# A change to a kernel

A Trainium2 kernel in raw Bass. Each change is traced through the code before it is run; then its result is given, and at the end why.

## The inputs

From the reference program:

~~~python
D_MODEL = 1024
BATCH = 1
SEQ = 1024
DEPTH = 2
DEC_BATCH = 1
DEC_SEQ = 512
PAST_LEN = 128
GRID_W = 64
NA_HEADS = 8
NA_HEAD_DIM = 64
NA_WIN_ROWS = 8
NA_WIN_COLS = 16
NA_W = NA_HEADS * NA_HEAD_DIM
CONV_CH = 512
CONV_WIDTH = 31
MLA_HEADS = 8
MLA_NOPE = 64
MLA_ROPE = 32
MLA_V = 64
Q_LORA = 256
KV_LORA = 128
ROPE_THETA = 10000.0
ATTN_BLOCK = 128
MLA_W = MLA_HEADS * MLA_V
FNET_GROUPS = 4
FNET_GROUP_DIM = 128
FNET_W = FNET_GROUPS * FNET_GROUP_DIM
PLE_DIM = 256
EPS = 1e-6
N_EVEN = (DEPTH + 1) // 2
N_ODD = DEPTH // 2
EVEN_SPLITS = (NA_W, NA_W, NA_W, NA_W, CONV_CH, CONV_CH, CONV_CH)
ODD_SPLITS = (Q_LORA, KV_LORA, MLA_ROPE, MLA_W, FNET_W, FNET_W)
EVEN_IN = sum(EVEN_SPLITS)
ODD_IN = sum(ODD_SPLITS)
kernel_name = "hybrid_natten_conformer_mla_fnet_encoder"
_drawn_inputs = setup_inputs
def setup_inputs(seed: int = 0) -> dict:
    key = jax.random.key(seed)
    ks = jax.random.split(key, 24)
    f32 = jnp.float32
    def nrm(k, shape, fan_in):
        return jax.random.normal(k, shape, f32) * (fan_in ** -0.5)
    def gain(k, shape):
        return 1.0 + 0.02 * jax.random.normal(k, shape, f32)
    return {
        "x_prompt": jax.random.normal(ks[0], (BATCH, SEQ, D_MODEL), f32),
        "x_sample": jax.random.normal(ks[1], (DEC_BATCH, DEC_SEQ, D_MODEL), f32),
        "p_prompt": jax.random.normal(ks[2], (DEPTH, BATCH, SEQ, PLE_DIM), f32),
        "p_sample": jax.random.normal(ks[3], (DEPTH, DEC_BATCH, DEC_SEQ, PLE_DIM), f32),
        "g_pre": gain(ks[4], (DEPTH, D_MODEL)),
        "g_post": gain(ks[5], (DEPTH, D_MODEL)),
        "w_ple": nrm(ks[6], (DEPTH, PLE_DIM, D_MODEL), PLE_DIM),
        "w_ple_gate": nrm(ks[7], (DEPTH, D_MODEL, D_MODEL), D_MODEL),
        "w_in_e": nrm(ks[8], (N_EVEN, D_MODEL, EVEN_IN), D_MODEL),
        "rpb": 0.1 * jax.random.normal(ks[9], (N_EVEN, NA_HEADS, 2 * NA_WIN_ROWS - 1, 2 * NA_WIN_COLS - 1), f32),
        "dw_w": nrm(ks[10], (N_EVEN, CONV_WIDTH, CONV_CH), CONV_WIDTH),
        "dw_b": 0.02 * jax.random.normal(ks[11], (N_EVEN, CONV_CH), f32),
        "cln_g": gain(ks[12], (N_EVEN, CONV_CH)),
        "cln_b": 0.02 * jax.random.normal(ks[13], (N_EVEN, CONV_CH), f32),
        "w_out_e": nrm(ks[14], (N_EVEN, NA_W + CONV_CH, D_MODEL), NA_W + CONV_CH),
        "w_in_o": nrm(ks[15], (N_ODD, D_MODEL, ODD_IN), D_MODEL),
        "q_norm_g": gain(ks[16], (N_ODD, Q_LORA)),
        "kv_norm_g": gain(ks[17], (N_ODD, KV_LORA)),
        "w_uq": nrm(ks[18], (N_ODD, Q_LORA, MLA_HEADS * (MLA_NOPE + MLA_ROPE)), Q_LORA),
        "w_ukv": nrm(ks[19], (N_ODD, KV_LORA, MLA_HEADS * (MLA_NOPE + MLA_V)), KV_LORA),
        "w_out_o": nrm(ks[20], (N_ODD, MLA_W + FNET_W, D_MODEL), MLA_W + FNET_W),
    }
def setup_inputs(seed=0):
    import zlib
    import numpy as np
    out = dict(_drawn_inputs(seed))
    spreads = {}
    factors = {'g_post': 2.951,
     'rpb': 3.265,
     'cln_g': 3.467,
     'cln_b': 3.714,
     'q_norm_g': 8.0,
     'kv_norm_g': 8.0}
    for name, (base, spread) in spreads.items():
        noise = np.random.default_rng([zlib.crc32(name.encode()), seed]).standard_normal(out[name].shape)
        drawn = base * np.exp(spread * noise) if base else spread * noise
        out[name] = __import__('jax').numpy.asarray(drawn.astype(out[name].dtype))
    for name, factor in factors.items():
        out[name] = (out[name] * factor).astype(out[name].dtype)
    return out
~~~

## The kernel

This version passes the check below. Parts that the changes do not touch are left out, as marked.

~~~python
import math
from contextlib import ExitStack
import concourse.bass as bass
from concourse import mybir
import numpy as np
F32 = mybir.dt.float32
F32R = mybir.dt.float32r
ALU = mybir.AluOpType
ACT = mybir.ActivationFunctionType
AX = mybir.AxisListType
P = 128
D = 1024
SEQS = (1024, 512)
TOK = sum(SEQS)
# ... lines 15 to 19 left out
DH = 64
ROPE = 32
# ... lines 22 to 38 left out
class Ctx:
# ... lines 40 to 54 left out
    def sem(self, name):
        s = self.nc.alloc_semaphore(name=name)
        self.sems.append(s)
        return s
# ... lines 59 to 83 left out
    def sb(self, name, shape, dt=F32):
        return self.stack.enter_context(self.nc.sbuf_tensor(name, shape, dt))
# ... lines 86 to 93 left out
    def sb(self, name, shape, dt=F32):
        off = -(-self.at // 32) * 32
        self.at = off + 4 * math.prod(shape[1:])
        return self.nc.alloc_sbuf_tensor_at(name, list(shape), dt, offset=off)
# ... lines 98 to 109 left out
    hi = g.W[0][:, pair % 2, off:off + QCOLS]
    lo = g.W[1][:, pair % 2, off:off + QCOLS]
# ... lines 112 to 167 left out
def in_even(g, na, os):
    nc = g.nc
    names = ["u0", "u1", "q", "v", "k", "ga", "gb"]
    sb = g.region(g.after_rows).sb
# ... lines 172 to 198 left out
    ps = st.enter_context(nc.psum_tensor("ie_ps", [P, 6, HALF], F32))
    ps_n = st.enter_context(nc.psum_tensor("ie_ps_n", [P, 2, HALF], F32))
# ... lines 201 to 275 left out
    def _(sp):
# ... lines 277 to 287 left out
        for t in range(4):
            load_x(t)
            if t == 1:
                sp.dma_start(g.ident[:], g.c_ident).then_inc(ident_in, 16)
# ... lines 292 to 378 left out
    def _(act):
# ... lines 380 to 402 left out
        for u, kd in enumerate(kinds):
# ... lines 404 to 427 left out
            else:
# ... lines 429 to 431 left out
                dst = stage_hi[:, s % 4].bitcast(F32) if kd == "v" else stage_hi[:, s % 4]
                act.activation(by_tile(n, dst), from_rows(n, ps[:, u % 6]), ACT.Copy, scale=SCALE[n]).then_inc(ev_act, 1)
    @g.cur.vector
    def _(dve):
# ... lines 436 to 486 left out
        def low_unit(u):
# ... lines 488 to 491 left out
            dst, src = by_tile(n, stage[:, sl]), from_rows(n, ps[:, u % 6])
# ... lines 493 to 534 left out
    def _(pe):
        def conv_rows(t):
# ... lines 537 to 539 left out
            for c in range(4):
                tr = pe.transpose(ps_n[:, t % 2, c * P:(c + 1) * P], cin[:, t % 2, c * P:(c + 1) * P], g.ident[:])
            tr.then_inc(conv_t, 1)
        def turn_group(v):
# ... lines 544 to 547 left out
            for j in range(4):
                tr = pe.transpose(turned_at(v)[:, j * P:(j + 1) * P], x_at(4 * b + j)[:, k * P:(k + 1) * P], g.ident[:])
            tr.then_inc(htr, 1)
# ... lines 551 to 562 left out
        for i, n in enumerate(names):
            project(g, pe, n, n[0] in "uqk", U_FIRST if i == 0 else U_ORDER if i == 1 else FM_ORDER, ps, 12 * i, before, mm_done, 6,
                    step=step if i == 0 else None)
    st.close()
# ... lines 567 to 573 stand in the diff
    def __getitem__(self, name):
        return self.sems[name]
    def give(self, eng, *names):
        for n in names:
            if self.CREDIT[n]:
                eng.sem_inc(self[n], self.CREDIT[n])
    def wait(self, eng, name, count):
        eng.wait_ge(self[name], count + self.CREDIT[name])
J = 2 * NT
DRAIN = 10
def pair_loop(eng, body, drain=None):
    body(0, range(J), lambda i: 0 <= i < J)
    with eng.Fori(1, HEADS // 2) as pair:
        body(pair * 2, range(J), lambda i: True)
    for step in range(J, J + DRAIN):
# ... lines 589 to 612 stand in the diff
W0 = (0, 8, 24, 32)
COLTYPE = (0, 1, 1, 2)
NA_T = 12
NA_U = 6
# ... lines 617 to 620 left out
class EvenHeads:
    def __init__(self, g):
# ... lines 623 to 625 left out
        self.T = e[:, 1536:3840].rearrange("p (b a k) -> p b a k", b=2, a=3)
        self.v_raw = e[:, 3840:5376].rearrange("p (w d) -> p w d", d=DH)
        self.rowm = e[:, 5376:6144].rearrange("p (b k) -> p b k", b=2)
        self.K = g.W[0][:, 1, 0:TOK]
# ... lines 630 to 638 stand in the diff
    def load_first_rows(self, sp):
        self.load_rows(sp, 0)
        sp.dma_start(self.rowm.rearrange("p b k -> p (b k)"), self.g.c_rowm).then_inc(self.rowm_in, 16)
# ... lines 642 to 648 stand in the diff
        load_head(self.g, sp, 0, self.K, self.Q1, self.Q2, self.qk_in)
    def clear_first(self, dve, mm_done, used):
        dve.wait_ge(mm_done, used)
        for q in (self.Q2, self.odd_Q2):
            dve.memset(q.bitcast(F32), 0.0).then_inc(self.zeroed, 1)
    def first_table(self, pool):
        pool.wait_ge(self.xt_in, 16)
        pool.wait_ge(self.rowm_in, 16)
        for b in range(2):
            row_masked(pool, self.T[:, b], self.xt, self.rowm, b).then_inc(self.tabled, 1)
# ... lines 659 to 663 left out
def row_masked(pool, dst, xt, rowm, b):
    return pool.tensor_tensor(dst, xt[:, :, P * (1 - b):P * (4 - b)],
                              rowm[:, b].rearrange("p (a k) -> p a k", a=1).broadcast_to([P, 3, 384]), ALU.add)
def natten(g, even, rows, os):
    nc = g.nc
    with ExitStack() as st:
        region = g.region(g.base)
        sb = lambda name, shape, dt=F32: region.sb("na_" + name, shape, dt)
# ... lines 672 to 678 stand in the diff
        vraw = sb("v_raw", [P, 24, P])
        V = sb("v", [P, 2, 24, P], F32R)
        S = sb("s", [P, 3, 384])
        mins, tick = sb("min", [P, 3]), sb("tick", [P, 3])
        sums, rinv = sb("sums", [P, NA_U, 2]), sb("rinv", [P, 2, 2])
        PT = [sb("pt_hi", [P, 2, 6, P], F32R), sb("pt_lo", [P, 2, 6, P], F32R)]
        pv_sb = sb("pv", [P, 2, 256])
        out = sb("out", [P, 2, NT, P])
        ps_s = st.enter_context(nc.psum_tensor("na_ps_s", [P, 2, HALF], F32))
        ps_t = st.enter_context(nc.psum_tensor("na_ps_t", [P, 2, 2, HALF], F32))
        ps_pv = st.enter_context(nc.psum_tensor("na_ps_pv", [P, HALF], F32))
        ps_back = st.enter_context(nc.psum_tensor("na_ps_back", [P, HALF], F32))
# ... lines 691 to 702 stand in the diff
        def chunks(u):
            return 3 if prompt(u) else 2
        @g.block("natten").sync
        def _(sp):
            def load_qk(h):
                if h >= 2:
                    sp.wait_ge(scored, NA_T * (h - 1))
                load_head(g, sp, h, K[h % 2], Q1[h % 2], Q2[h % 2], qk_in[h % 2])
            def load_xt(h):
# ... lines 712 to 714 left out
                sp.dma_start(xt[h % 2].rearrange("p a k -> p (a k)"), g.xt3[h]).then_inc(xt_in[h % 2], 16)
            def load_v(hp):
# ... lines 717 to 719 left out
                for w in range(4):
                    sp.dma_start(vraw[:, 6 * w:6 * w + 6, cols],
                                 g.v.rearrange("c r b d -> (c r) b d")[4 * W0[w]:4 * W0[w] + P, :, hp * P:(hp + 1) * P][:, :, cols]).then_inc(v_in, 16)
            def store(hp):
                sp.wait_ge(normed, 2 * NA_U * (hp + 1))
                for b in range(NB):
                    sp.dma_start(g.attn[0].rearrange("(b r m c) d -> b c r m d", b=NB, r=8, m=4)[b, :, :, :, hp * P:(hp + 1) * P],
                                 out[:, hp % 2, 4 * b:4 * b + 4]).then_inc(attn_out[hp % 2], 16)
# ... lines 728 to 754 left out
            for i in range(2):
                sp.wait_ge(attn_out[i], 16 * NB * HEADS // 4)
        @g.cur.gpsimd
        def _(pool):
            def table(h):
                s = h % 2
                pool.wait_ge(xt_in[s], 16 * (h // 2 + 1))
                if h >= 2:
                    pool.wait_ge(minned, NA_T * (h - 1))
                for b in range(2):
                    row_masked(pool, T[s][:, b], xt[s], rowm, b).then_inc(tabled, 1)
            def split_v(h):
                s = h % 2
                raw = vraw[:, :, s * DH:s * DH + DH] if h else even.v_raw
                if h == 0:
                    pool.wait_ge(even.v_in, 64)
                    pool.wait_ge(*projected)
                else:
                    pool.wait_ge(v_in, 64 * (h // 2 + 1))
                if h >= 2:
                    pool.wait_ge(weighed, NA_U * (h - 1))
# ... lines 776 to 794 left out
        def _(pe):
            def scores(j):
                h, i = j // NA_T, j % NA_T
                s, (b, cb), n = h % 2, NA_TILE[i], NA_KEYS[i]
                if i == 0:
                    pe.wait_ge(qk_in[s], QK_IN * (h // 2 + 1))
# ... lines 801 to 806 left out
                dst = ps_s[:, j % 2, 0:P * n].rearrange("p (r k) -> p r k", k=P)
                pe.matmul(dst, Q1[s][:, q:q + P], keys, start=True, stop=False)
                pe.matmul(dst, Q2[s][:, q:q + P], keys, start=False, stop=True).then_inc(scored, 1)
            def turn(j):
# ... lines 811 to 816 left out
                for c in range(chunks(u)):
                    tr = pe.transpose(ps_t[:, u % 2, a, c * P:(c + 1) * P], S[:, j % 3, c * P:(c + 1) * P], g.ident[:])
                tr.then_inc(turned, 1)
            def weigh(u):
# ... lines 821 to 826 left out
                if u >= 1:
                    pe.wait_ge(copied, u)
                else:
                    pe.wait_ge(*g.in_even_normed)
                if prompt(u):
                    both = ps_pv[:, 0:256].rearrange("p (a q) -> p a q", a=2)
# ... lines 833 to 835 left out
                    for part in range(2):
                        pe.matmul(ps_pv[:, 0:P], v(cw, 0), PT[part][:, u % 2, 0], start=False, stop=False, skip_group_check=True)
                        mm = pe.matmul(ps_pv[:, P:2 * P], v(cw, 3), PT[part][:, u % 2, 5], start=False, stop=part == 1, skip_group_check=True)
                else:
                    for a in range(2):
                        for part in range(2):
                            for c in range(2):
                                mm = pe.matmul(ps_pv[:, a * P:(a + 1) * P], v(2 * i + a, 4 + c), PT[part][:, u % 2, 2 * a + c],
                                               start=a + part + c == 0, stop=part + c == 2, skip_group_check=True)
# ... lines 845 to 857 stand in the diff
                        scores(2 * u + a)
                    if 0 <= u - 1 < NPAIRS:
                        turn(2 * (u - 1) + a)
                if 0 <= u - 3 < NPAIRS:
# ... lines 862 to 865 left out
        def _(act):
            def exp(j):
                act.wait_ge(minned, j + 1)
                n = P * NA_KEYS[j % NA_T]
                act.activation(S[:, j % 3, 0:n], S[:, j % 3, 0:n], ACT.Exp, bias=mins[:, j % 3:j % 3 + 1], scale=-1.0,
                               accum_out=sums[:, j // 2 % NA_U, j % 2:j % 2 + 1]).then_inc(exped, 1)
            def high(u):
                act.wait_ge(turned, 2 * u + 2)
                if u >= 2:
                    act.wait_ge(weighed, u - 1)
                n = chunks(u) * P
                act.copy(PT[0][:, u % 2, 0:2 * chunks(u)].rearrange("p (a c) k -> p a (c k)", a=2), ps_t[:, u % 2, :, 0:n]).then_inc(hi, 1)
            def copy(u):
                act.wait_ge(weighed, u + 1)
                if u >= 2:
                    act.wait_ge(back, u - 1)
                act.copy(pv_sb[:, u % 2], ps_pv[:, 0:256]).then_inc(copied, 1)
# ... lines 883 to 891 left out
        def _(dve):
            def minimum(j):
                h, i = j // NA_T, j % NA_T
                s, (b, cb), n = h % 2, NA_TILE[i], NA_KEYS[i]
                if i == 0:
                    dve.wait_ge(xt_in[s], 16 * (h // 2 + 1))
# ... lines 898 to 907 left out
                at = lambda part: PT[part][:, u % 2, 0:2 * chunks(u)].rearrange("p (a c) k -> p a (c k)", a=2)
                dve.tensor_tensor(at(1), ps_t[:, u % 2, :, 0:n], at(0).bitcast(F32), ALU.subtract).then_inc(lo, 1)
            def norm(u):
                h, i = u // NA_U, u % NA_U
# ... lines 912 to 918 stand in the diff
                    for done in g.in_even_stored:
# ... lines 920 to 926 stand in the diff
                for a in range(2):
                    if u < NPAIRS:
                        minimum(2 * u + a)
                if 0 <= u - 2 < NPAIRS:
# ... lines 931 to 934 left out
def rows_turned(pe, src, dst, ident, n):
    for k in range(n):
        tr = pe.transpose(dst[:, k * P:(k + 1) * P], src[:, k * P:(k + 1) * P], ident)
    return tr
class OutRows:
# ... lines 940 to 944 left out
        before = len(g.sems)
        sem = lambda n: g.sem(f"op{l}_{n}")
        self.rows_in = [sem("rows_in0"), sem("rows_in1")]
        self.side_in = [sem(f"side_in{i}") for i in range(4)]
        self.hi, self.lo = sem("hi"), sem("lo")
# ... lines 950 to 955 left out
    def load_side(self, sp, t):
        if self.l:
            dst, src = self.side(t).rearrange("p (c t) -> p c t", c=4), self.g.dmix[:, :, t * P:(t + 1) * P].rearrange("c p t -> p c t")
        else:
            dst, src = self.side(t), tiles_of(self.g.gate_b, t)
        sp.dma_start(dst, src).then_inc(self.side_in[t % 4], 16)
# ... lines 962 to 996 left out
        sem = lambda n: g.sem(pre + n)
        self.w_in, self.w_split = sem("pw_in"), sem("pw_split")
        self.p_in, self.p_split, self.mm = [sem("pp_in0"), sem("pp_in1")], sem("pp_split"), sem("ple_mm")
# ... lines 1000 to 1008 left out
        hi, lo = self.w[c]
# ... lines 1010 to 1014 left out
        hi, lo = [x[:, u % 2] for x in self.p]
# ... lines 1016 to 1024 left out
def out_proj(g, l, rows, ple):
# ... lines 1026 to 1028 left out
    with ExitStack() as st:
        inb, rows_in, side_in, hi, lo = rows.inb, rows.rows_in, rows.side_in, rows.hi, rows.lo
        mix = g.region(rows.end).sb(pre + "mix", [P, 2, HALF])
        region = g.region(rows.end + 8 * D)
        sb = lambda name, shape, dt=F32: region.sb(pre + name, shape, dt)
# ... lines 1034 to 1037 left out
        ps = st.enter_context(nc.psum_tensor(pre + "ps", [P, 8, HALF], F32))
        sem = lambda n: g.sem(pre + n)
# ... lines 1040 to 1213 left out
        def _(pe):
# ... lines 1215 to 1224 left out
            def turn_side(t):
# ... lines 1226 to 1230 left out
                rows_turned(pe, rows.side(t), half_at("side", t), g.ident[:], 4).then_inc(turned, 1)
# ... lines 1232 to 1236 left out
            def turn_main(t):
# ... lines 1238 to 1240 left out
                rows_turned(pe, mix[:, t % 2], half_at("main", t), g.ident[:], 4).then_inc(turned, 1)
# ... lines 1242 to 1255 left out
            for step in range(NT + 2):
# ... lines 1257 to 1262 left out
                if step >= 2:
# ... lines 1264 to 1269 left out
                    rows_turned(pe, inb[:, t % 2, 2:4].rearrange("p a c -> p (a c)"), full_at(t), g.ident[:], 8).then_inc(turned, 1)
        g.end()
def gate(g, l, ple, od, spent):
    nc = g.nc
    pre = f"gt{l}_"
    dst = g.x2 if l == 0 else g.y
    with ExitStack() as st:
        region = g.region(OP_ROWS)
        sb = lambda name, shape, dt=F32: region.sb(pre + name, shape, dt)
# ... lines 1279 to 1286 left out
        ps = st.enter_context(nc.psum_tensor(pre + "ps", [P, 2, HALF], F32))
        ps_t = st.enter_context(nc.psum_tensor(pre + "ps_t", [P, 2, D], F32))
        sem = lambda n: g.sem(pre + n)
        rows_in, gpre_in, x2a_in = [sem(f"rows_in{i}") for i in range(3)], sem("gpre_in"), [sem("x2a_in0"), sem("x2a_in1")]
        mm_done, tanhed, x2_rows, squared, pooled = sem("mm"), sem("tanhed"), sem("x2_rows"), sem("squared"), sem("pooled")
        stored = [sem(f"stored{i}") for i in range(3)]
        h_rows, turned, copied = sem("h_rows"), sem("turned"), sem("copied")
# ... lines 1294 to 1475 left out
        self.L = [g.region(g.base + 30720 * i).sb(f"la_{n}_part", [P, 3, TOK], F32R) for i, n in enumerate(("hi", "lo"))]
# ... lines 1477 to 1485 left out
        self.S = {"S2": at(73728, "s2", 4, HTOK), "S4": at(86016, "s4", 4, HTOK), "S3": at(98304, "s3", 4, HTOK)}
# ... lines 1487 to 1492 left out
        sem = lambda n: g.nc.alloc_semaphore(name="io_" + n)
        self.hi, self.lo, self.mm = sem("hi"), sem("lo"), sem("mm")
# ... lines 1495 to 1527 left out
class OddSums:
# ... lines 1529 to 1552 left out
    def store(self, sp, s):
        group, k = divmod(s, 4)
        sp.wait_ge(self.summed, 4 * (s + 1))
        dst = self.g.odd_sums[group, :, :, k * HALF:(k + 1) * HALF].rearrange("t p c -> p t c")
# ... lines 1557 to 1560 left out
def in_odd(g, od):
# ... lines 1562 to 1567 left out
    ps = st.enter_context(nc.psum_tensor("io_ps", [P, 6, HALF], F32))
    ps_t = st.enter_context(nc.psum_tensor("io_ps_t", [P, 2, HALF], F32))
    junk = ps_t[:, 0]
    sem = lambda n: g.sem("io_" + n)
    copied, taken, tanhed, gated, squared, pooled, latent_ops = (
        sem("copied"), sem("taken"), sem("tanhed"), sem("gated"), sem("squared"), sem("pooled"), sem("latent_ops"))
    consts_in, turned, hi, kr_copied = sem("consts_in"), sem("turned"), sem("lat_hi"), sem("kr_copied")
    sums = {n: sem("sum_" + n) for n in ("S1", "S2", "S3", "S4")}
    kr_stored, lat_in, stored = [sem(f"kr_stored{i}") for i in range(3)], [sem(f"lat_in{i}") for i in range(4)], [sem(f"stored{i}") for i in range(4)]
    lo, mm_done = la.done, od.mm
# ... lines 1578 to 1881 left out
    def _(pe):
        def turn(t):
# ... lines 1884 to 1889 left out
            for k in range(4):
                n = min(P, LATS - k * P)
                tr = pe.transpose(ps_t[0:n, t % 2, k * P:(k + 1) * P], od.lat[:, t % 4, k * P:k * P + n], g.ident[:])
# ... lines 1893 to 1929 left out
class Operands:
# ... lines 1931 to 1933 left out
        sb = lambda name, shape, dt=F32: region.sb("ml_" + name, shape, dt)
# ... lines 1935 to 1940 left out
        self.prepped = g.sem("ml_prepped")
# ... lines 1942 to 1949 left out
    def prep(self, g, pool, h, s):
# ... lines 1951 to 1958 left out
        pool.tensor_tensor(self.V[:, s, :, DH:P], self.xv[:], self.V[:, s, :, 0:DH].bitcast(F32), ALU.subtract).then_inc(self.prepped, 1)
def latent_fnet(g, la, ml):
# ... lines 1961 to 1965 left out
    qscale = g.region(g.base + 52224).sb("la_qscale", [P, TOK])
# ... lines 1967 to 1970 left out
    dft_ch = g.region(end + 1536).sb("fn_dft_ch", [P, 2 * P])
# ... lines 1972 to 1975 left out
    alt = g.region(g.base + 114048).sb("fn_alt", [1, HALF])
    halves = lambda ap: ap.rearrange("p (r e k) -> p r e k", e=2, k=P)
    Y = [[halves(ml.Q[i][:, 1]) for i in range(2)], [halves(ml.K[1 - i][:, 1]) for i in range(2)]]
    S = g.region(ml.end - 4 * TOK).sb("fn_s", [P, TOK])
# ... lines 1980 to 1982 left out
    ps = st.enter_context(nc.psum_tensor("la_ps", [P, 4, HALF], F32))
    ps_a, ps_b = ps[:, 0:2], ps[:, 2:4]
    L = la.L
    sem = lambda n: g.sem("la_" + n)
    scale_in, mm_done, by_act, by_dve, stored = sem("scale_in"), sem("mm"), sem("by_act"), sem("by_dve"), [sem(f"stored{i}") for i in range(NS)]
    sem = lambda n: g.sem("fn_" + n)
# ... lines 1989 to 2011 left out
    def _(sp):
# ... lines 2013 to 2022 left out
        sp.dma_start(qscale[:], g.c_qscale).then_inc(scale_in, 16)
        load(0)
        sp.dma_start(dft_ch[:], g.c_dft_ch).then_inc(consts_in, 16)
# ... lines 2026 to 2028 left out
        for i, (kind, n) in enumerate(groups):
            evacuated(sp, 3 * i + 2)
            src = stage[i % NS][:]
            if kind == "v":
                dst = g.vv[3 * n * P:(3 * n + 3) * P, :].rearrange("(t p) c -> p t c", p=P)
                src = src.rearrange("p (t c) -> p t c", c=HALF)
            elif kind == "k":
                dst = g.kn[2 * n:2 * n + 2].rearrange("h d t -> (h d) t")
            else:
                dst = g.qs[n]
            sp.dma_start(dst, src).then_inc(stored[i % NS], 16)
# ... lines 2040 to 2043 left out
            if i == 12:
                sp.wait_ge(folded, 3 * FOLDS)
                sp.dma_start(alt[:], g.c_alt).then_inc(alt_in, 16)
# ... lines 2047 to 2069 left out
    def _(dve):
        def fold(c):
# ... lines 2072 to 2081 left out
            for i, (t0, n) in enumerate(SEQ):
                dve.tensor_reduce(fsum[:, c, i], x[:, t0:t0 + n].rearrange("p (s two) -> p two s", two=2), AX.X, ALU.add).then_inc(folded, 1)
# ... lines 2084 to 2109 left out
        for i, (kind, n) in enumerate(groups):
# ... lines 2111 to 2115 left out
            if kind == "q":
                if i >= NS:
                    dve.wait_ge(stored[i % NS], 16 * (i // NS))
                for j in range(3):
# ... lines 2120 to 2122 left out
                    dve.tensor_tensor(stage[i % NS][:, cols], ps[:, u % 4], qscale[:, cols], ALU.mult).then_inc(by_dve, 1)
# ... lines 2124 to 2194 left out
    def _(pe):
# ... lines 2196 to 2213 left out
        def tokens(c, i, e):
# ... lines 2215 to 2222 left out
            dst, done = ((ps_a, a_mm), (ps_b, b_mm))[e]
# ... lines 2224 to 2273 left out
        for c in range(NGR):
# ... lines 2275 to 2282 left out
            pe.matmul(ps_half[:, 0:2], dft_ch[:, 0:P], falt[:, c], start=True, stop=True).then_inc(half_mm, 1)
# ... lines 2284 to 2294 left out
def mla(g, ml, bl, wb):
    nc = g.nc
    with ExitStack() as st:
        region = g.region(ml.end)
        sb = lambda name, shape, dt=F32: region.sb("mla_" + name, shape, dt)
        S = sb("s", [P, 2, 2 * HALF])
        mins = sb("min", [P, 3])
        sums, rinv = sb("sums", [P, NG, 2]), sb("rinv", [P, 2, 2])
        PT = [sb("pt_hi", [P, 2, 8, 256], F32R), sb("pt_lo", [P, 2, 8, 256], F32R)]
        pv_sb = sb("pv", [P, 2, 256])
        out = sb("out", [P, NT, HALF])
        ps_s = st.enter_context(nc.psum_tensor("mla_ps_s", [P, 2, 2 * HALF], F32))
# ... lines 2307 to 2313 stand in the diff
        LAST_STEPS = (-3, -2, -1, 0, 1, 2, 3)
# ... lines 2315 to 2327 stand in the diff
            wb.load_raw(sp, 0)
            for h in range(2, HEADS):
                sp.wait_ge(ml.prepped, h * ml.PREPS)
                ml.load(g, sp, h, slice(h * DH, (h + 1) * DH))
# ... lines 2332 to 2338 left out
            for w in range(4):
                if w == 1:
                    pl.wait(sp, "weighed", (HEADS - 1) * NG)
# ... lines 2342 to 2348 left out
        def _(pool):
            for h in range(1, HEADS):
                pl.wait(pool, "weighed", (h - 1) * NG)
# ... lines 2352 to 2357 left out
        def _(pe):
            pl.give(pe, "turned", "weighed", "back")
            pe.wait_ge(*g.fnet_half)
            def scores(h, j):
                t, s = j % NT, j // NT
                if t == 0:
                    pe.wait_ge(ml.prepped, h * ml.PREPS + (s + 1) * ml.PREPS)
                pl.wait(pe, "exped", h * NT + (j - 1))
# ... lines 2366 to 2370 left out
                mm.then_inc(pl["scored"], 1)
            def turn(h, j, b):
                if b == 0:
                    pl.wait(pe, "exped", h * NT + (j + 1))
                q = bat(j) + b
                pl.wait(pe, "lo", h * nb + (q - 1))
                for i in range(4):
                    tr = pe.transpose(ps_t[:, q % 2, i * P:(i + 1) * P], S[:, j % 2, (4 * b + i) * P:(4 * b + i + 1) * P], g.ident[:])
                tr.then_inc(pl["turned"], 1)
            def weigh(h, q, half):
                if half == 0:
                    pl.wait(pe, "lo", h * nb + bat(2 * q + 2))
                    pl.wait(pe, "copied", h * NG + q)
                k0, n = KEYS[2 * q % NT]
                for c in range(half * n // 2, (half + 1) * n // 2):
                    for part in range(2):
                        mm = pe.matmul(ps_pv[:, 0:256], ml.V[:, q // NG % 2, k0 + c], PT[part][:, q % 2, c],
                                       start=c + part == 0, stop=c + part == n)
                if half:
                    mm.then_inc(pl["weighed"], 1)
            def body(h, steps, live):
                for step in steps:
# ... lines 2393 to 2400 left out
                    if step % 2 and live(step - 7):
                        pe_back(pe, h * NG, (step - 7) // 2)
            pair_loop(pe, body)
        @g.cur.scalar
        def _(act):
            pl.give(act, "copied", "exped")
            def exp(h, j):
                pl.wait(act, "minned", h * NT + (j + 1))
                w = KEYS[j % NT][1] * P
                act.activation(S[:, j % 2, 0:w], ps_s[:, j % 2, 0:w], ACT.Exp, bias=mins[:, j % 3:j % 3 + 1], scale=-1.0,
                               accum_out=sums[:, j % NT // 2, j % 2:j % 2 + 1]).then_inc(pl["exped"], 1)
            def hi(h, j):
                if j % 2 == 0:
                    pl.wait(act, "weighed", h * NG + (j // 2 - 1))
# ... lines 2415 to 2417 left out
                for b in range(ML_BATCHES[j % NT]):
                    q = bat(j) + b
                    pl.wait(act, "turned", h * nb + (q + 1))
                    act.copy(PT[0][:, j // 2 % 2, 4 * b:4 * b + 4, j % 2 * P:(j % 2 + 1) * P],
                             ps_t[:, q % 2].rearrange("p (c k) -> p c k", k=P)).then_inc(pl["hi"], 1)
            LAST = HEADS * NT
            for step in range(LAST + DRAIN):
                if 0 <= step - 2 < LAST:
                    hi(0, step - 2)
                if step % 2 and 0 <= step - 5 < LAST:
                    act_copy(act, 0, (step - 5) // 2)
# ... lines 2429 to 2431 left out
                    wb.high(act, W_HIGH[step])
                if step == LAST + 4:
                    act.wait_ge(ml.prepped, HEADS * ml.PREPS)
                    for N in range(AHEAD):
# ... lines 2436 to 2442 stand in the diff
            def lo(h, j):
                for b in range(ML_BATCHES[j % NT]):
                    q = bat(j) + b
                    pl.wait(dve, "hi", h * nb + (q + 1))
                    at = lambda part: PT[part][:, j // 2 % 2, 4 * b:4 * b + 4, j % 2 * P:(j % 2 + 1) * P]
                    dve.tensor_tensor(at(1), ps_t[:, q % 2].rearrange("p (c k) -> p c k", k=P), at(0).bitcast(F32),
                                      ALU.subtract).then_inc(pl["lo"], 1)
            def body(h, steps, live):
                for step in steps:
                    if live(step):
                        minimum(h, step)
                    if step % 2 == 0 and live(step - 8):
                        q = (step - 8) // 2
                        dst = out[:, 2 * (q % NG):2 * (q % NG) + 2, bass.ds(h * DH + q // NG * DH, DH)]
                        dve_invert(dve, h * NG, q)
                        dve_norm(dve, h * NG, q, dst)
# ... lines 2459 to 2470 left out
NU = 7 * HT
RING, AHEAD = 6, 5
X1_STEP = [32, 33, 34, 36, 37, 38, 42, 43, 44, 46, 47, 48]
class Blocks:
    def __init__(self, g):
# ... lines 2476 to 2489 left out
        sem = lambda n: g.sem("bl_" + n)
        self.side_in, self.main_copied, self.copied = [sem("side_in0"), sem("side_in1")], sem("main_copied"), sem("copied")
        self.hi, self.lo, self.mm = sem("hi"), sem("lo"), sem("mm")
        self.sums = {n: sem("sum_" + n) for n in ("S1", "S2", "S3", "S4")}
# ... lines 2494 to 2509 left out
    def wait_rows(self, eng, m, half, k, j):
        if m:
            eng.wait_ge(self.copied, half * HT + j + 1)
# ... lines 2513 to 2516 left out
    def wait_source(self, eng, N):
        m, j, name = self.name(N)
        if name in self.sums:
            eng.wait_ge(self.sums[name], HT * m + j + 1)
# ... lines 2521 to 2534 left out
    def sum_s3(self, eng, m, j):
        eng.wait_ge(self.lo, self.entry(m, "A11", j) + 1)
        self.wait_rows(eng, m, 1, 0, j)
        eng.tensor_tensor(self.row(0, 0, j), self.row(0, 0, j), self.row(1, 0, j), ALU.subtract).then_inc(self.sums["S3"], 1)
    def sum_s2(self, eng, m, j):
        eng.wait_ge(self.sums["S3"], HT * m + j + 1)
# ... lines 2541 to 2543 left out
        eng.tensor_tensor(self.s2(m, j), self.row(1, 1, j), self.row(0, 0, j), ALU.subtract).then_inc(self.sums["S2"], 1)
    def sum_s1(self, eng, m, j):
        eng.wait_ge(self.sums["S3"], HT * m + j + 1)
        self.wait_rows(eng, m, 1, 1, j)
        eng.tensor_tensor(self.row(1, 0, j), self.row(1, 0, j), self.row(1, 1, j), ALU.add).then_inc(self.sums["S1"], 1)
    def sum_s4(self, eng, m, j):
        eng.wait_ge(self.lo, self.entry(m, "A12", j) + 1)
        eng.wait_ge(self.sums["S2"], HT * m + j + 1)
        eng.tensor_tensor(self.row(0, 1, j), self.row(0, 1, j), self.s2(m, j), ALU.subtract).then_inc(self.sums["S4"], 1)
# ... lines 2553 to 2557 left out
        sem = lambda n: g.sem("wb_" + n)
        self.raw_in, self.summed, self.hi, self.lo = sem("raw_in"), sem("summed"), sem("hi"), sem("lo")
# ... lines 2560 to 2620 left out
def out_and_gate(g, bl, wb):
# ... lines 2622 to 2624 left out
    with ExitStack() as st:
        ps_e = st.enter_context(nc.psum_tensor("og_ps_e", [P, 2, HALF], F32))
        ps = st.enter_context(nc.psum_tensor("og_ps", [P, 4, HALF], F32))
        ps_t = st.enter_context(nc.psum_tensor("og_ps_t", [P, 2, HALF], F32))
        turned_at = lambda t: (ps_t if t >= HT or t % 2 else ps_e)[:].rearrange("p a c -> p (a c)")
        sem = lambda n: g.sem("og_" + n)
# ... lines 2631 to 2763 left out
        def _(act):
# ... lines 2765 to 2767 left out
            def copy_rows(t):
                act.wait_ge(turned, t + 1)
                act.copy(bl.raw[:, :, :, t * P:(t + 1) * P].rearrange("p k e c -> p e k c"),
                         turned_at(t).rearrange("p (e k c) -> p e k c", e=2, c=P)).then_inc(bl.copied, 1)
# ... lines 2772 to 2787 left out
            for N in range(N_ALL + 1):
# ... lines 2789 to 2797 left out
                if N < HT or NU <= N < NU + HT or NU + 2 * HT <= N < NU + 3 * HT:
# ... lines 2799 to 2801 left out
                    dst = bl.u[:, N] if N < HT else bl.o11[:, N - NU] if N < NU + HT else saved(N - NU - 2 * HT)
                    act.copy(dst, ps[:, N % 4]).then_inc(u_copied, 1)
# ... lines 2804 to 2810 left out
        def _(dve):
# ... lines 2812 to 2854 left out
            def consume_gate(n):
# ... lines 2856 to 2863 left out
                elif i == 4:
                    dve.wait_ge(gate_taken, gate_count(3, j))
                    dve.wait_ge(bl.lo, bl.entry(1, "S2", j) + 1)
                    dve.wait_ge(bl.sums["S4"], HT + j + 1)
# ... lines 2868 to 2915 left out
        def _(pe):
# ... lines 2917 to 2941 left out
            def turn_main(t):
# ... lines 2943 to 2945 left out
                rows_turned(pe, bl.mix[:, t % 2], ps_t[:, t % 2], g.ident[:], 4).then_inc(main_turned, 1)
            def turn_x1(t):
                pe.wait_ge(x1_rows, 4 * (t + 1))
                if t >= HT:
                    pe.wait_ge(bl.copied, t)
                elif t >= 2:
                    pe.wait_ge(bl.copied, t - 1)
                else:
                    pe.wait_ge(bl.main_copied, NT)
                rows_turned(pe, bl.x[:, t % 3], turned_at(t), g.ident[:], 8).then_inc(turned, 1)
            def embedding(e):
                c = UNITS[e][1]
                if e < 2:
                    pe.wait_ge(bl.copied, HT - 1)
# ... lines 2960 to 2976 left out
        g.end()
def build(nc, io, phases=99):
    with ExitStack() as stack:
        g = Ctx(nc, stack)
# ... lines 2981 to 2988 stand in the diff
        g.raw_rounded = g.region(raw_at).sb("w_raw_rounded", [P, 2, QCOLS], F32R)
        g.raw_tiles = g.region(raw_at).sb("w_raw_tiles", [P, 4, HALF])
        g.ident = g.sb("ident", [P, P])
        g.zero = g.sb("zero", [P, 1])
# ... lines 2993 to 3008 left out
        def even_layer():
            even, os = EvenHeads(g), OddSums(g)
            in_even(g, even, os)
            rows = OutRows(g, 0)
            natten(g, even, rows, os)
# ... lines 3014 to 3028 left out
def lay_out(inputs):
    f = {k: np.ascontiguousarray(np.asarray(v)) for k, v in inputs.items()}
    chunks = lambda w: w.reshape(-1, P, w.shape[-1]).transpose(1, 0, 2).reshape(P, -1)
    def pair(*parts):
        a = np.concatenate([chunks(x) for x in parts], axis=1)
        return np.concatenate([a, np.zeros((P, PAIRCOLS - a.shape[1]), np.float32)], axis=1)
    p_fm = np.concatenate([f["p_prompt"][:, 0], f["p_sample"][:, 0]], 1).reshape(2, NT, P, PLE // P, P).transpose(0, 1, 4, 3, 2)
# ... lines 3036 to 3039 left out
    swap = lambda w: np.concatenate([w[..., ROPE // 2:], w[..., :ROPE // 2]], -1)
    uq = f["w_uq"][0].reshape(256, HEADS, DH + ROPE)
    uq = np.concatenate([uq, swap(uq[..., DH:])], -1).reshape(256, HEADS * P)
# ... lines 3043 to 3045 left out
    by = {
        "u0": pair(np.concatenate(ublk(0) + ublk(1), 1)), "u1": pair(np.concatenate(ublk(2) + ublk(3), 1)),
        "q": pair(q), "v": pair(v), "k": pair(k), "ga": pair(ga), "gb": pair(gb),
        "lat": pair(np.concatenate([cq, ckv, kr, swap(kr), np.zeros((D, 64), np.float32)], 1)),
# ... lines 3050 to 3056 left out
    def dft(n, fn):
        a = np.arange(n // 2)
        return (fn(2 * np.pi * (np.outer(a, a) % n) / n) * 0.5 / np.sqrt(n * P)).astype(np.float32)
# ... lines 3060 to 3062 left out
    dft_ch = np.concatenate([np.cos(a), -np.sin(a)], 1).astype(np.float32)
    alt = (1.0 - 2.0 * (np.arange(HALF) % 2))[None]
    pos = np.concatenate([np.arange(s, dtype=np.float32) for s in SEQS])
    inv = (np.float32(10000.0) ** (-np.arange(0, ROPE, 2, dtype=np.float32) / np.float32(ROPE))).astype(np.float32)
    ang = pos[:, None] * inv[None, :]
    cos, sin = np.cos(ang).astype(np.float32), np.sin(ang).astype(np.float32)
    rope_k = np.concatenate([cos, cos, -sin, sin], 1).reshape(NT, P, 2 * ROPE).transpose(1, 0, 2)
    c = np.float32((DH + ROPE) ** -0.5)
    qscale = np.full((P, TOK), -c, np.float32)
    qscale[DH:] = -c * np.concatenate([cos, cos, -sin, sin], 1).T
    qc, qr = np.arange(P) // 8, np.arange(P) % 8
    xt3 = np.full((HEADS, P, 3, 16, 32), -BIG, np.float32)
    for ct, cb in ((0, 0), (1, 1), (2, 3)):
# ... lines 3076 to 3083 left out
        xt3[:, :, ct] = np.where((known[:, :, None] & inside[:, None, :])[None], taken, np.float32(-BIG))
    xt3 = xt3.reshape(HEADS, P, 3, 4, 4, 32).transpose(0, 1, 2, 3, 5, 4)
    rowm = np.zeros((P, 2, 3, 32, 4), np.float32)
    for b in range(2):
        first = np.clip(8 * b + qr - 4, 0, 8)
        key = 4 * b + np.arange(12)
        taken = (key[None] >= first[:, None]) & (key[None] < first[:, None] + 8)
        rowm[:, b] = np.where(taken, np.float32(0.0), np.float32(-BIG)).reshape(P, 3, 1, 4)
    dw = np.concatenate([f["dw_w"][0].T, f["dw_b"][0][:, None]], 1).reshape(4, P, TAPS + 1).transpose(1, 0, 2)
    cols = lambda v: v.reshape(-1, P).T
    arrays = {
# ... lines 3095 to 3101 stand in the diff
        "dw": dw, "xt3": xt3.reshape(HEADS, P, 1536), "c_rowm": rowm.reshape(P, 768),
        "c_rope_k": rope_k, "c_qscale": qscale, "c_dft_ch": dft_ch, "c_alt": alt,
    }
    return {k: np.ascontiguousarray(v, np.float32) for k, v in arrays.items()}
def kernel(**inputs):
# ... lines 3107 to 3110 left out
    io = {n: nc.dram_tensor(n, a.shape, F32, kind="ExternalInput").ap() for n, a in arrays.items()}
    io["y"] = nc.dram_tensor("y", (TOK, D), F32, kind="ExternalOutput").ap()
    build(nc, io)
    y = run(nc, [arrays], core_ids=[0]).results[0]["y"]
    return y[:SEQS[0]][None], y[SEQS[0]:][None]
~~~

## The check

Each version is built for the chip and then run in the instruction-level simulator with its race detector on. The run must end, and the outputs must be finite and agree with the reference within bounds. A version can fail by a data race, a semaphore race, a deadlock, NaN or inf, wrong values, a read of memory that it has not written, or a refusal by the build. The simulator fills memory that was never written with NaN and refuses most reads of bytes that still belong to an earlier tile.

## Change 1, to the kernel above

~~~diff
--- before.py
+++ after.py
@@ -567,7 +567,7 @@
 NG = NT // 2
 class Pipeline:
     CREDITS = {"scored": 0, "minned": 2, "exped": 0, "turned": 3, "hi": 0, "lo": 2, "weighed": NG + 1,
-              "copied": 1, "back": 2, "inverted": 0, "normed": 1, "prepped": 1}
+              "copied": 1, "back": 2, "inverted": 0, "joined": 1, "normed": 1, "prepped": 1}
     def __init__(self, g, name, **credits):
         self.CREDIT = {**self.CREDITS, **credits}
         self.sems = {n: g.sem(f"{name}_{n}") for n in self.CREDIT}
@@ -589,24 +589,29 @@
         body(HEADS - 2, [step], lambda i: i < J)
         if drain:
             drain(step)
-def attention_tail(g, pl, ps_pv, ps_back, pv_sb, sums, rinv, fold, fold_in):
+def halves(ps_back):
+    return ps_back[:, 0:2 * P].rearrange("p (a t d) -> p a d t", a=2, t=2)
+def added(ps_back):
+    return ps_back[:, 2 * P:3 * P].rearrange("p (a d) -> p a d", a=2)
+def attention_tail(g, pl, ps_pv, ps_back, pv_sb, sums, rinv):
     def act_copy(act, h6, q):
         pl.wait(act, "weighed", h6 + q + 1)
         pl.wait(act, "back", h6 + q - 1)
         act.copy(pv_sb[:, q % 2], ps_pv[:, 0:256]).then_inc(pl["copied"], 1)
     def pe_back(pe, h6, q):
-        pe.wait_ge(fold_in, 16)
         pl.wait(pe, "copied", h6 + q + 1)
-        pl.wait(pe, "normed", h6 + q)
+        pl.wait(pe, "joined", h6 + q)
         for a in range(2):
-            mm = pe.matmul(ps_back[:, a * DH:(a + 1) * DH], pv_sb[:, q % 2, a * P:(a + 1) * P], fold[:], start=True, stop=True)
-        mm.then_inc(pl["back"], 1)
+            tr = pe.transpose(ps_back[:, a * P:(a + 1) * P], pv_sb[:, q % 2, a * P:(a + 1) * P], g.ident[:])
+        tr.then_inc(pl["back"], 1)
     def dve_invert(dve, h6, q):
         dve.reciprocal(rinv[:, q % 2], sums[:, q % NG]).then_inc(pl["inverted"], 1)
     def dve_norm(dve, h6, q, dst):
         pl.wait(dve, "back", h6 + q + 1)
+        dve.tensor_reduce(added(ps_back), halves(ps_back), AX.X, ALU.add).then_inc(pl["joined"], 1)
         pl.wait(dve, "inverted", h6 + q + 1)
-        dve.tensor_tensor(dst, ps_back[:, 0:P].rearrange("p (a d) -> p a d", a=2),
+        pl.wait(dve, "joined", h6 + q + 1)
+        dve.tensor_tensor(dst, added(ps_back),
                           rinv[:, q % 2].rearrange("p (a o) -> p a o", o=1).broadcast_to([P, 2, DH]),
                           ALU.mult).then_inc(pl["normed"], 1)
     return act_copy, pe_back, dve_invert, dve_norm
@@ -630,9 +635,8 @@
         self.Q1 = g.W[0][:, 1, TOK:2 * TOK]
         self.Q2 = g.W[1][:, 1, 0:TOK]
         self.odd_Q2 = g.W[1][:, 1, PAIRCOLS - TOK:PAIRCOLS]
-        self.fold = e[:, 6144:6144 + DH]
         sem = lambda n: g.sem("na_" + n)
-        self.qk_in, self.xt_in, self.v_in, self.rowm_in, self.fold_in = sem("qk_in0"), sem("xt_in0"), sem("v_in0"), sem("rowm_in"), sem("fold_in")
+        self.qk_in, self.xt_in, self.v_in, self.rowm_in = sem("qk_in0"), sem("xt_in0"), sem("v_in0"), sem("rowm_in")
         self.zeroed, self.tabled = sem("zeroed0"), sem("tabled0")
     def load_rows(self, sp, h):
         sp.dma_start(self.xt.rearrange("p a k -> p (a k)"), self.g.xt3[h]).then_inc(self.xt_in, 16)
@@ -642,7 +646,6 @@
         for w in range(4):
             sp.dma_start(self.v_raw[:, 6 * w:6 * w + 6],
                          self.g.v.rearrange("c r b d -> (c r) b d")[4 * W0[w]:4 * W0[w] + P, :, 0:DH]).then_inc(self.v_in, 16)
-        sp.dma_start(self.fold, self.g.c_fold).then_inc(self.fold_in, 16)
     def load_first_heads(self, sp, mm_done, used):
         sp.wait_ge(mm_done, used)
         sp.wait_ge(self.zeroed, 2)
@@ -672,7 +675,6 @@
         rowm = even.rowm
         xt = [even.xt, sb("xt", [P, 3, 512])[:]]
         T = [even.T, sb("table", [P, 2, 3, 384])[:]]
-        fold = even.fold
         Q1 = [even.Q1, sb("q_hi", [P, TOK], F32R)[:]]
         Q2 = [even.Q2, even.odd_Q2]
         K = [even.K, sb("k", [P, TOK], F32R)[:]]
@@ -691,12 +693,13 @@
         sem = lambda n: g.sem("na_" + n)
         qk_in, xt_in = [even.qk_in, sem("qk_in1")], [even.xt_in, sem("xt_in1")]
         QK_IN = 16 * 3
-        v_in, fold_in, attn_out = sem("v_in"), even.fold_in, [sem("attn_out0"), sem("attn_out1")]
+        v_in, attn_out = sem("v_in"), [sem("attn_out0"), sem("attn_out1")]
         tabled, vsplit = sem("tabled"), sem("vsplit")
         first_tabled = even.tabled
         projected = g.in_even_mm(84)
         scored, minned, exped, turned = sem("scored"), sem("minned"), sem("exped"), sem("turned")
-        hi, lo, weighed, copied, back, inverted, normed = [sem(n) for n in ("hi", "lo", "weighed", "copied", "back", "inverted", "normed")]
+        hi, lo, weighed, copied, back, joined, inverted, normed = [
+            sem(n) for n in ("hi", "lo", "weighed", "copied", "back", "joined", "inverted", "normed")]
         NTILES, NPAIRS = HEADS * NA_T, HEADS * NA_U
         def prompt(u):
             return u % NA_U >= 2
@@ -845,13 +848,11 @@
                 mm.then_inc(weighed, 1)
             def turn_back(u):
                 pe.wait_ge(copied, u + 1)
-                if u == 0:
-                    pe.wait_ge(fold_in, 16)
-                else:
-                    pe.wait_ge(normed, u)
+                if u >= 1:
+                    pe.wait_ge(joined, u)
                 for a in range(2):
-                    mm = pe.matmul(ps_back[:, a * DH:(a + 1) * DH], pv_sb[:, u % 2, a * P:(a + 1) * P], fold[:], start=True, stop=True)
-                mm.then_inc(back, 1)
+                    tr = pe.transpose(ps_back[:, a * P:(a + 1) * P], pv_sb[:, u % 2, a * P:(a + 1) * P], g.ident[:])
+                tr.then_inc(back, 1)
             for u in range(NPAIRS + 4):
                 for a in range(2):
                     if u < NPAIRS:
@@ -912,7 +913,9 @@
                 hp = h // 2
                 dve.reciprocal(rinv[:, u % 2], sums[:, u % NA_U]).then_inc(inverted, 1)
                 dve.wait_ge(back, u + 1)
+                dve.tensor_reduce(added(ps_back), halves(ps_back), AX.X, ALU.add).then_inc(joined, 1)
                 dve.wait_ge(inverted, u + 1)
+                dve.wait_ge(joined, u + 1)
                 if hp >= 2 and h % 2 == 0 and i == 0:
                     dve.wait_ge(attn_out[hp % 2], 16 * NB * (hp // 2))
                 if u == 0:
@@ -920,7 +923,7 @@
                         dve.wait_ge(*done)
                 t0, t1 = NA_QPOS[2 * i], NA_QPOS[2 * i + 1]
                 dve.tensor_tensor(out[:, hp % 2, t0:t1 + 1:t1 - t0, h % 2 * DH:h % 2 * DH + DH],
-                                  ps_back[:, 0:P].rearrange("p (a d) -> p a d", a=2),
+                                  added(ps_back),
                                   rinv[:, u % 2].rearrange("p (a o) -> p a o", o=1).broadcast_to([P, 2, DH]),
                                   ALU.mult).then_inc(normed, 1)
             for u in range(NPAIRS + 4):
@@ -2307,7 +2310,6 @@
         ps_t = st.enter_context(nc.psum_tensor("mla_ps_t", [P, 2, HALF], F32))
         ps_pv = st.enter_context(nc.psum_tensor("mla_ps_pv", [P, HALF], F32))
         ps_back = st.enter_context(nc.psum_tensor("mla_ps_back", [P, HALF], F32))
-        fold, fold_in = sb("fold", [P, DH]), g.sem("mla_fold_in")
         pl = Pipeline(g, "mla", minned=0, exped=2)
         CHUNKS = {2: range(5), 3: range(5, 10), 4: range(10, 14), 6: range(14, 21), 7: range(21, 28)}
         STEPS = (-3, -2, -1, 0, 3, 4, 5)
@@ -2315,13 +2317,12 @@
         W_HIGH = {NT * h + (LAST_STEPS if h == HEADS - 1 else STEPS)[i]: p for h, c in CHUNKS.items() for i, p in enumerate(c)}
         g.attn_rows = out
         g.wait_attn = lambda eng, q: pl.wait(eng, "normed", (HEADS - 1) * NG + q)
-        act_copy, pe_back, dve_invert, dve_norm = attention_tail(g, pl, ps_pv, ps_back, pv_sb, sums, rinv, fold, fold_in)
+        act_copy, pe_back, dve_invert, dve_norm = attention_tail(g, pl, ps_pv, ps_back, pv_sb, sums, rinv)
         nb = sum(ML_BATCHES)
         def bat(j):
             return nb * (j // NT) + sum(ML_BATCHES[:j % NT])
         @g.block("mla").sync
         def _(sp):
-            sp.dma_start(fold[:], g.c_fold).then_inc(fold_in, 16)
             sp.wait_ge(ml.prepped, ml.PREPS)
             ml.load(g, sp, 1, slice(DH, 2 * DH))
             sp.wait_ge(*g.fnet_mm)
@@ -2436,7 +2437,7 @@
                         bl.high(act, N)
         @g.cur.vector
         def _(dve):
-            pl.give(dve, "lo", "normed")
+            pl.give(dve, "lo", "joined", "normed")
             def minimum(h, j):
                 pl.wait(dve, "scored", h * NT + (j + 1))
                 dve.tensor_reduce(mins[:, j % 3:j % 3 + 1], ps_s[:, j % 2, 0:KEYS[j % NT][1] * P], AX.X, ALU.min).then_inc(pl["minned"], 1)
@@ -2981,8 +2982,8 @@
         g.x, g.y, g.wall, g.dw, g.xt3, g.cln = (io[n] for n in ("x", "y", "wall", "dw", "xt3", "cln"))
         g.lat_g, g.p_fm, g.w_ple = io["lat_g"], io["p_fm"], io["w_ple"]
         g.g_pre_cols, g.g_pre_row, g.g_post = io["g_pre_cols"], io["g_pre_row"], io["g_post"]
-        g.c_ident, g.c_fold, g.c_rowm, g.c_rope_k, g.c_qscale, g.c_dft_ch, g.c_alt = (
-            io["c_" + n] for n in ("ident", "fold", "rowm", "rope_k", "qscale", "dft_ch", "alt"))
+        g.c_ident, g.c_rowm, g.c_rope_k, g.c_qscale, g.c_dft_ch, g.c_alt = (
+            io["c_" + n] for n in ("ident", "rowm", "rope_k", "qscale", "dft_ch", "alt"))
         g.dram()
         raw_at = -(-nc.sbuf_base // 32) * 32
         g.raw = g.sb("w_raw", [P, 2, QCOLS])
@@ -3095,7 +3096,7 @@
         "p_fm": p_fm.reshape(2, NT, P, PLE), "w_ple": w_ple.reshape(2, P, 2, 2 * HALF),
         "x": np.concatenate([f["x_prompt"][0], f["x_sample"][0]], 0),
         "wall": np.stack([by[n] for n in WALL]),
-        "c_ident": np.eye(P, dtype=np.float32), "c_fold": np.concatenate([np.eye(DH), np.eye(DH)], 0),
+        "c_ident": np.eye(P, dtype=np.float32),
         "g_pre_cols": cols(f["g_pre"][0]), "g_pre_row": f["g_pre"][1:2], "g_post": f["g_post"],
         "cln": np.stack([f["cln_g"][0], f["cln_b"][0]]),
         "lat_g": np.concatenate([cols(f["q_norm_g"][0]), cols(f["kv_norm_g"][0])], 1),
~~~

### Trace

1. The hunks, in order.
 - `Pipeline.CREDITS` gains `"joined": 1`.
 - `halves` and `added` are new views of `ps_back`. `attention_tail` loses `fold, fold_in`. `pe_back` becomes two transposes gated by `joined`. `dve_norm` gains a `tensor_reduce` and a wait.
 - `EvenHeads` and `load_first_rows` lose `fold`, its semaphore and its DMA.
 - `natten` loses `fold`, gains semaphore `joined`, and `turn_back` and `norm` change in the same way.
 - `mla` loses the `fold` tile, `mla_fold_in` and one DMA. `give` adds `"joined"`.
 - `build` and `lay_out` drop `c_fold`.

2. Shapes and values. `pv_sb[:, u % 2, a * P:(a + 1) * P]` is [128, 128]: 64 output features from the high part of V and 64 from the low part, by 128 queries. The old matmul used two stacked 64-wide identities, so it gave query rows holding feature d plus feature d+64. The transpose gives [128 queries, 128]. `halves` splits columns 0..255 as a=2, t=2, d=64 and puts t innermost: index a·128 + t·64 + d. Reducing over X adds column d to column d+64 inside each a. `added` is columns 256..383 as [P, 2, 64]. This is the same sum. Does it leave the bank? The last byte is 384·4 = 1536, below 2048. It closes.

3. Operand legality. The transposes are fp32 from SBUF into PSUM with `g.ident`, the form `turn` already uses. `tensor_reduce` on VectorE has one PSUM input and an fp32 PSUM output. The Trainium skill allows 4-byte writes there and at most one tensor input from PSUM. The final `tensor_tensor` reads `added` from PSUM and `rinv` from SBUF, so again one PSUM input. Three free dimensions are within the engine's patterns. Legal.

4. Accumulation bits. Could a transpose add to stale data in `ps_back`? The old matmuls used `start=True`; the new ones are transposes, the operation used for `ps_t`, which is rewritten every pair with correct results expected. VectorE's write to columns 256..383 neither sets nor clears the bits, and no matmul targets those columns. The reduce overwrites them each time. It closes.

5. `joined` counts in `natten`, which has no credit. u=0: `turn_back` waits `copied >= 1` only. `norm(0)` waits `back >= 1`, the reduce raises `joined` to 1, and VectorE waits `joined >= 1`. u=1: PE waits `joined >= 1`. u=47 (8 heads times 6): PE waits 47; VectorE afterwards waits 48. No cycle: the reduce needs only `back`, which needs the previous `joined`.

6. `joined` counts in `mla`, with credit 1. `pl.give(dve, "lo", "joined", "normed")` gives 1. For `pe_back` q=0, h6=0 the wait is 0 + 1 = 1, met by the credit. `dve_norm` waits 0+1+1 = 2, met by the credit plus its own reduce. q=1: PE waits 2. A middle head with h6=6·h and q beyond 5 continues the same count, since both sides use `h6 + q`. The last is q=47 overall: PE waits 48, VectorE 49. Only VectorE increments it. No other increment can satisfy these waits.

7. `normed` in `mla` keeps credit 1 and keeps its increment, so `g.wait_attn`, which uses `pl.wait(eng, "normed", ...)`, still counts as before. In `natten`, `store` waits `normed >= 2 * NA_U * (hp + 1)`, unchanged.

8. Same-engine hazards. Does `norm` read `added` before the reduce has landed? `wait joined >= u+1` stands between them, which the Trainium skill requires for a VectorE read after write. Does reduce u+1 overwrite `added` while norm u still reads it? Both are on VectorE, with `reciprocal` of u+1 and earlier work between, but no printed wait shows norm u's multiply complete before reduce u+1. The read after write closes; the overwrite stays open.

9. PE against VectorE on columns 0..255. Transposes u+1 overwrite what reduce u reads. `joined >= u+1` comes from that reduce's completion. Ordered.

10. PE against VectorE on the bank. Norm u reads columns 256..383 while transposes u+1 write 0..255 of the same bank, and PE now waits `joined`, not `normed`. Is there an order from elsewhere? In `natten` the calls of `turn_back` and `norm` are left out. The loop of NPAIRS + 4 steps fits both running four steps behind. Under that reading, `weigh(u+2)` precedes `turn_back(u+1)` on PE and needs the low half of u+2, which VectorE does just before norm u. Nothing printed then makes PE wait for norm u itself.

11. How near are they in time? After that low half, PE must still run `weigh(u+2)`: at least eight fp32 matmuls for a sample pair and perhaps more for a prompt pair. VectorE has a reciprocal, a reduce and a 128-column multiply, provided `back` u+1 is already in. The multiply follows the reduce directly. No byte is shared. The Trainium skill says a collision needs access in the same cycle to one bank and quadrant, and calls for a guard by bank, not address. So the guard has been weakened: no overlap of bytes, but a bank pair held apart only by the work between.

12. The same pair in `mla`. `dve_norm` of q runs at step 2q+8, `pe_back` of q+1 at step 2q+9. Lines 2393 to 2400 and 2459 onwards, holding the turns and low halves, are left out. PE's turns wait `lo`, whose later steps on VectorE come after the norm in its loop, so an order may exist there; it cannot be proven from the printed lines.

13. Removed waits and memory. `fold_in` protected only `fold`. Every reader of `fold` is gone: `turn_back`, `pe_back`, `attention_tail`. `g.ident` is loaded in `in_even` and PE transposes with it there and in `turn`, ahead of `turn_back`. The `mla` `fold` tile was allocated last among the printed tiles, so nothing printed moves. `c_fold` leaves both `build` and `lay_out`. Three semaphores go or come; none overflows.

14. First write of `ps_back` in `natten`. The old u=0 wait on `fold_in` said nothing of PSUM. `turn_back(0)` still follows `weigh(0)` on PE, which waits `g.in_even_normed`. It closes.

15. Weighing. Values, counts and legality all close; step 8's overwrite stays open. The riskiest access is norm u's read of `added(ps_back)` beside the next transposes. It is closed for bytes by disjoint columns and by `pe.wait_ge(joined, u)`, and in time by `weigh` standing between; only a check that demands order per bank would refuse it. That data race is the most serious alternative. The forecast is a pass, with that reservation.

Verdict before the run: it passes the check (chance of passing: 60 in 100).

### Result

The version failed with a data race.

~~~text
PsumBankConflict: PSUM bank conflict (core 0): PE WRITE(na_ps_back) and the earlier DVE READ(na_ps_back) both use PSUM bank 7, partitions 0-31, and nothing orders them: the earlier instruction is DVE instruction #384 and engine PE is only synchronized with DVE instructions through #383.
Prior Instruction I-6257 : DVE TensorTensor wait:S[ie_stored3]>=192 out=[dt.float32@na_out_4058_set+1024:[[3072, 128], [128, 2], [1, 64]]] in=[dt.float32@na_ps_back_set+256:[[512, 128], [1, 128]], dt.float32@na_rinv_4054_set:[[4, 128], [1, 2], [0, 64]]] op=AluOpType.mult  update:S[na_normed]++1
Current Instruction I-4462 :  PE Matmult wait:S[na_joined]>=1 out=[dt.float32@na_ps_back_set:[[512, 128], [1, 128]]] in=[dt.float32@ident_set:[[128, 128], [1, 128]], dt.float32@na_pv_4057_set+256:[[512, 128], [1, 128]]] start_tensor_calc=True stop_tensor_calc=True is_transpose=True tile_size=(128, 128) tile_position=(0, 0) 
~~~

## Trying a fix

Step 10 found this: I-4462, the second-pair transpose behind `joined >= 1`, writes `na_ps_back` while norm 0's multiply, VectorE #384, may still read bank 7; PE knows only #383. PE must wait `normed`, raised by the bank's last reader. Step 12's `pe_back` has the same slip.

~~~diff
--- before.py
+++ after.py
@@ -601,5 +601,5 @@
     def pe_back(pe, h6, q):
         pl.wait(pe, "copied", h6 + q + 1)
-        pl.wait(pe, "joined", h6 + q)
+        pl.wait(pe, "normed", h6 + q)
         for a in range(2):
             tr = pe.transpose(ps_back[:, a * P:(a + 1) * P], pv_sb[:, q % 2, a * P:(a + 1) * P], g.ident[:])
@@ -850,5 +850,5 @@
                 pe.wait_ge(copied, u + 1)
                 if u >= 1:
-                    pe.wait_ge(joined, u)
+                    pe.wait_ge(normed, u)
                 for a in range(2):
                     tr = pe.transpose(ps_back[:, a * P:(a + 1) * P], pv_sb[:, u % 2, a * P:(a + 1) * P], g.ident[:])
~~~

Each multiply waits for its reduce through `joined` and then raises `normed`, so `normed` covers both VectorE accesses to the bank. Counts are those of the version before the change: u in `natten`, and h6 + q plus the credit of 1 in `mla`. No cycle arises, since norm u needs only `back` u+1. `joined` stays as VectorE's own wait. The remaining risk is a fault in the PSUM reduce or its views that the stop at the second pair hid. Chance of passing: 88 in 100.

The patched version passed the check.

The run confirms that waiting on `normed` orders PE behind the multiply and shows no further fault in the patched version; the patched version was not run on a chip. It cures the fault, and gives up the overlap of the multiply with the next transposes, while the transposes and the reduce stay. The `pe_back` hunk was not tested alone. That `pe_back` "has the same slip" rests on left-out lines, as step 12 says: the message names only `na_ps_back`, and whether `mla` lacked an order was not shown. The forecast's "norm u needs only `back` u+1" is false: `dve.wait_ge(*done)` and `attn_out` are waited too, though neither stopped the run.

## Why change 1 failed

The rule is per bank, not per byte: by the Trainium skill's PSUM page, two engines may not touch one bank and quadrant at once, and disjoint columns still collide. Before the change, `normed` protected both places, since it was raised by VectorE's last access to `ps_back`. On a chip, accesses that coincide raise `PSUM_COLLISION` and can return wrong data; whether they coincide here was not run.

The trace in hindsight. Step 10 found the missing order; step 11 then argued from timing, and step 15 closed it on that. Step 11 says "The multiply follows the reduce directly". For u=0 that is false: between them the printed code has `if u == 0:` with `for done in g.in_even_stored:` and `dve.wait_ge(*done)`, and later heads may wait `attn_out`. The multiply can therefore sit waiting on a store while PE runs on.

Step 15 set this aside as something that "only a check that demands order per bank would refuse", though step 11 itself cites the page's guard by bank. Step 11's "fp32 matmuls" are float32r ones, since `V` and `PT` are both `F32R`, and its "more for a prompt pair" is wrong: with the lines left out, that pair runs eight too.

Step 13's "Three semaphores go or come" is a miscount: two `fold_in` go and two `joined` come, which makes four. Step 5's "the reduce needs only `back`" leaves out the multiply of the pair before it on the same engine, which has waits of its own.

To carry over. When a wait that keeps two engines apart on a PSUM bank is moved to an earlier instruction, find the other engine's last access to that bank and quadrant, other columns included, and require an order after it: a semaphore raised by that access, or by something ordered after it. Work lying between two engines does not count as order.
